# A change to a kernel

A Trainium2 kernel in raw Bass. Each change is traced through the code before it is run; then its result is given, and at the end why.

## The inputs

From the reference program:

~~~python
D_MODEL = 1024
BATCH = 1
SEQ = 1024
DEPTH = 1
DEC_BATCH = 8
DEC_SEQ = 8
PAST_LEN = 4096
PAGE_SIZE = 128
BRANCH_WIDTH = 512
N_BRANCH = 3
A_HEADS = 8
A_NOPE = 64
A_ROPE = 32
A_QK = A_NOPE + A_ROPE
A_VDIM = BRANCH_WIDTH // A_HEADS
KV_LORA = 256
Q_LORA = 384
ROPE_BASE = 10000.0
Q_BLOCK = 128
B_HEADS = 8
B_EXPAND = 128
B_VDIM = BRANCH_WIDTH // B_HEADS
B_FDIM = B_HEADS * B_EXPAND
HGRN_CHUNK = 32
N_MEM = 256
C_HEADS = 4
C_HDIM = BRANCH_WIDTH // C_HEADS
EPS = 1e-6
SPLITS = (Q_LORA, KV_LORA, A_ROPE, BRANCH_WIDTH, B_FDIM, B_FDIM, BRANCH_WIDTH, BRANCH_WIDTH,
          BRANCH_WIDTH, BRANCH_WIDTH, N_BRANCH * D_MODEL)
D_IN = sum(SPLITS)
kernel_name = "hybrid_mla_hgrn2_memxattn_gated_step"
_drawn_inputs = setup_inputs
def setup_inputs(seed: int = 0) -> dict:
    key = jax.random.key(seed)
    ks = jax.random.split(key, 24)
    f32 = jnp.float32
    n_pages = PAST_LEN // PAGE_SIZE
    n_used = DEC_BATCH * n_pages
    n_phys = n_used + n_used // 4
    def nrm(k, shape, sc):
        return jax.random.normal(k, shape, f32) * sc
    def gain(k, shape):
        return 1.0 + 0.1 * jax.random.normal(k, shape, f32)
    page_table = jax.random.permutation(ks[5], n_phys)[:n_used].reshape(DEC_BATCH, n_pages).astype(jnp.int32)
    return {
        "x_prompt": nrm(ks[0], (BATCH, SEQ, D_MODEL), 1.0),
        "x_sample": nrm(ks[1], (DEC_BATCH, DEC_SEQ, D_MODEL), 1.0),
        "mem_prompt": nrm(ks[2], (BATCH, N_MEM, D_MODEL), 1.0),
        "cache_kv_latent": nrm(ks[3], (DEPTH, n_phys, PAGE_SIZE, KV_LORA), 1.0),
        "cache_k_rope": nrm(ks[4], (DEPTH, n_phys, PAGE_SIZE, A_ROPE), 1.0),
        "page_table": page_table,
        "state_hgrn": nrm(ks[6], (DEPTH, DEC_BATCH, B_HEADS, B_EXPAND, B_VDIM), 0.5),
        "cache_mem_k": nrm(ks[7], (DEPTH, DEC_BATCH, N_MEM, C_HEADS, C_HDIM), 1.0),
        "cache_mem_v": nrm(ks[8], (DEPTH, DEC_BATCH, N_MEM, C_HEADS, C_HDIM), 1.0),
        "g_norm": gain(ks[9], (DEPTH, D_MODEL)),
        "w_in": nrm(ks[10], (DEPTH, D_MODEL, D_IN), D_MODEL ** -0.5),
        "g_q_lora": gain(ks[11], (DEPTH, Q_LORA)),
        "w_uq": nrm(ks[12], (DEPTH, Q_LORA, A_HEADS, A_QK), Q_LORA ** -0.5),
        "g_kv_lora": gain(ks[13], (DEPTH, KV_LORA)),
        "w_uk": nrm(ks[14], (DEPTH, KV_LORA, A_HEADS, A_NOPE), KV_LORA ** -0.5),
        "w_uv": nrm(ks[15], (DEPTH, KV_LORA, A_HEADS, A_VDIM), KV_LORA ** -0.5),
        "lb_logits": nrm(ks[16], (DEPTH + 1, B_FDIM), 1.0),
        "g_hgrn_out": gain(ks[17], (DEPTH, B_VDIM)),
        "g_mem_norm": gain(ks[18], (DEPTH, D_MODEL)),
        "w_mem_kv": nrm(ks[19], (DEPTH, D_MODEL, 2 * BRANCH_WIDTH), D_MODEL ** -0.5),
        "w_branch": nrm(ks[20], (DEPTH, N_BRANCH, BRANCH_WIDTH, D_MODEL), BRANCH_WIDTH ** -0.5),
        "w_out": nrm(ks[21], (DEPTH, D_MODEL, D_MODEL), D_MODEL ** -0.5),
        "g_final": gain(ks[22], (D_MODEL,)),
    }
def setup_inputs(seed=0):
    import zlib
    import numpy as np
    out = dict(_drawn_inputs(seed))
    spreads = {}
    factors = {'cache_kv_latent': 6.839,
     'cache_k_rope': 8.0,
     'g_q_lora': 8.0,
     'cache_mem_k': 5.263,
     'cache_mem_v': 4.138}
    for name, (base, spread) in spreads.items():
        noise = np.random.default_rng([zlib.crc32(name.encode()), seed]).standard_normal(out[name].shape)
        drawn = base * np.exp(spread * noise) if base else spread * noise
        out[name] = __import__('jax').numpy.asarray(drawn.astype(out[name].dtype))
    for name, factor in factors.items():
        out[name] = (out[name] * factor).astype(out[name].dtype)
    return out
~~~

## The kernel

This version passes the check below. Parts that the changes do not touch are left out, as marked.

~~~python
from contextlib import ExitStack
import concourse.bass as bass
from concourse import mybir
F32 = mybir.dt.float32
F32R = mybir.dt.float32r
I32 = mybir.dt.int32
BF16 = mybir.dt.bfloat16
ALU = mybir.AluOpType
ACT = mybir.ActivationFunctionType
AX = mybir.AxisListType
D = 1024
DC = D // 128
# ... lines 13 to 40 left out
def build(nc, x_prompt, x_sample, mem_prompt, lat_pool, rope_pool, page_table, state_in, mem_k, mem_v,
# ... lines 42 to 45 left out
    with ctx:
# ... lines 47 to 57 left out
        sems = []
        def sem(name):
            sems.append(nc.alloc_semaphore(name))
            return sems[-1]
# ... lines 62 to 250 left out
        with nc.Block() as block:
            @block.sync
            def _(sp):
                def tokens(i):
                    src, rows = tiles[i]
                    if FREED[i] is not None:
# ... lines 257 to 296 left out
            def _(pool):
                pool.dma_start(ones, c_ones).then_inc(s_const, 16)
                pool.dma_start(causal, c_causal).then_inc(s_const, 16)
                pool.dma_start(quadrant, c_quadrant).then_inc(s_const, 16)
                with nc.allow_non_contiguous_dma(reason="gains, a few words per partition"):
                    pool.dma_start(gq, g_q.rearrange("a (c p) -> p (a c)", p=128)).then_inc(s_const, 16)
                    pool.dma_start(gkv, g_kv.rearrange("a (c p) -> p (a c)", p=128)).then_inc(s_const, 16)
                    for half in range(2):
                        pool.dma_start(gho[64 * half:64 * half + 64, :], g_ho.rearrange("a v -> v a"))\
                            .then_inc(s_const, 16)
                for i in range(TILES + 1):
                    rows = tiles[i][1]
                    pool.wait_ge(s_hh, i + 1)
                    nc.gpsimd.tensor_tensor(hLow[:, :, 128 * i:128 * i + rows], raws[i % 2][:, :, 0:rows],
                                            hFirst[:, :, 128 * i:128 * i + rows].bitcast(F32), ALU.subtract).then_inc(s_hl, 1)
                pool.wait_ge(s_const, 16 * CONSTS)
                for n in range(2):
                    pool.wait_ge(s_gh, n + 1)
                    nc.gpsimd.tensor_tensor(gateLowR[n], gateRaw[n], gateHighR[n].bitcast(F32), ALU.subtract).then_inc(s_gl, 1)
# ... lines 316 to 700 left out
        with nc.Block() as block:
            @block.sync
            def _(sp):
                for i in range(TILES + 1):
                    rows = 128 if i < TILES else TN
                    sp.wait_ge(s_nt_ev[i % 2], i // 2 + 1)
                    if i < TILES:
                        lat, pe_ = lat_p[0, 0, 128 * i:128 * i + 128, :], rope_p[0, 0, 128 * i:128 * i + 128, :]
                    else:
                        lat, pe_ = (a[0].rearrange("b t c -> (b t) c") for a in (lat_s, rope_s))
                    sp.dma_start(lat, natural[i][0:rows, 0:KVL]).then_inc(s_st, 16)
                    sp.dma_start(pe_, natural[i][0:rows, KVL:KVL + ROPE]).then_inc(s_st, 16)
                for n in range(2):
                    sp.dma_start(flat(zLowR[n]).bitcast(F32), zD[1][:, n, :]).then_inc(s_hr, 16)
                for n in range(2, HA):
                    sp.wait_ge(s_u, UNITS * (n // 2 - 1) + WEIGHTS_USED)
                    head_weights(sp, n)
                sp.wait_ge(s_u, UNITS * PAIRS3)
                sp.wait_ge(s_s, LAST_PAIR)
                sp.wait_ge(s_qrot, HA)
                for c in range(DC):
                    sp.dma_start(hHighR[c].bitcast(F32), hD[:, c, :]).then_inc(s_hr, 16)
                for n in range(2):
                    sp.dma_start(flat((zHighR[0], secondHighR)[n]).bitcast(F32), zD[0][:, n, :]).then_inc(s_hr, 16)
                sp.wait_ge(s_hr, 16 * (DC + 4))
# ... lines 726 to 990 left out
        with nc.Block() as block:
            @block.sync
            def _(sp):
                for n in range(2, ITEMS4):
                    if n >= 3:
                        sp.wait_ge(s_zc, n - 2)
                    gate_weights(sp, n)
                sp.wait_ge(s_hf, 1)
                for b in range(R4):
                    request_keys(sp, b)
            @block.vector
            def _(dve):
                def weights(n):
                    dve.wait_ge(s_z[n % 3], 16 * (n // 3 + 1))
                    if n >= 3:
                        dve.wait_ge(s_zc, n - 2)
                    masked(flat(zHigh[n % 3]), flat(zLow[n % 3])).then_inc(s_zm, 1)
                for n in range(2, ITEMS4):
                    weights(n)
                    if 6 <= n < 10:
                        i = n - 6
                        dve.wait_ge(s_ze, 4)
                        nc.vector.tensor_tensor(gate[:, i, 0:TP], oT[:, i, :], gate[:, i, 0:TP], ALU.mult)
            @block.gpsimd
            def _(pool):
                def weights(n):
                    pool.wait_ge(s_zm, n - 1)
                    nc.gpsimd.tensor_tensor(flat(zLowR[n % 3]), flat(zLow[n % 3]), flat(zHigh[n % 3]), ALU.subtract)\
                        .then_inc(s_zl, 1)
                for n in range(2, ITEMS4):
                    weights(n)
            @block.scalar
            def _(act):
                def weights(n):
                    act.wait_ge(s_zl, n - 1)
                    nc.scalar.copy(flat(zHighR[n % 3]), flat(zHigh[n % 3])).then_inc(s_zh, 1)
                for n in range(ITEMS4):
                    if n + 2 < ITEMS4:
                        weights(n + 2)
                    act.wait_ge(s_zc, n + 1)
                    for x, src in zip(token_pieces(out4[n]), spans(4 * (n % 2))):
                        if 8 <= n < 12:
                            ins = nc.scalar.activation(x, src, ACT.Copy, scale=SCALE_C)
                        else:
                            ins = nc.scalar.activation(x, src, ACT.Silu)
                    ins.then_inc(s_ze, 1)
            @block.tensor
            def _(pe):
                for n in range(ITEMS4):
                    if n >= 2:
                        pe.wait_ge(s_zh, n - 1)
                    if n >= 2:
                        pe.wait_ge(s_ze, n - 1)
                    for c in range(DC):
                        low, high = hLowR[c], hHighR[c]
                        w_high, w_low = secondHighR if n == 1 else zHighR[n % 3], zLowR[n % 3]
                        for part, (w, x) in enumerate(((w_high, high), (w_high, low), (w_low, high))):
                            for s, (t0, tn) in enumerate(TOKEN_SPANS):
                                mm = nc.tensor.matmul(bank(4 * (n % 2) + s, n=tn), w[:, c, :], x[:, t0:t0 + tn],
                                                      start=c == 0 and part == 0, stop=c == DC - 1 and part == 2)
                        if n == ITEMS4 - 1 and c == KEYS_OVER - 1:
                            mm.then_inc(s_hf, 1)
                    mm.then_inc(s_zc, 1)
        work = Arena(base, WORDS)
        LSLOTS = 6
# ... lines 1056 to 1092 left out
        s_mk5 = [sem(f"new_mask_loaded{i}") for i in range(2)]
        s_kv = [sem(f"group_gathered{i}") for i in range(LSLOTS)]
        s_vs = [sem(f"value_slab_loaded{i}") for i in range(4)]
        s_im0 = sem("first_value_high_masked")
        s_il0 = sem("first_value_low_ready")
        s_ih0 = sem("first_value_split")
        s_rq = sem("pair_operands_ready")
        def rope_queries(b):
            return qPe[:, b, :, :].rearrange("p h t -> p (h t)")
        def operands(p):
            for a in range(2):
                nc.gpsimd.tensor_tensor(qpx[p % 2][:, a], rope_queries(2 * p + a).unsqueeze(1).to_broadcast([128, 4, HS]),
                                        quadrant.unsqueeze(2).to_broadcast([128, 4, HS]), ALU.mult).then_inc(s_rq, 1)
        def gather(pool, j):
            p, g, slot = j // G, j % G, j % LSLOTS
            for a in range(2):
                rows = rows_of_page[:, G * (2 * p + a) + g:G * (2 * p + a) + g + 1]
                pool.indirect_dma_start(out=lat[slot][:, a, :], out_offset=None, in_=lat_rows,
                                        in_offset=bass.IndirectOffsetOnAxis(ap=rows, axis=0)).then_inc(s_kv[slot], 16)
                pool.indirect_dma_start(out=rop[slot][:, a, :], out_offset=None, in_=rope_rows,
                                        in_offset=bass.IndirectOffsetOnAxis(ap=rows, axis=0)).then_inc(s_kv[slot], 16)
# ... lines 1114 to 1123 left out
        on = work.take(BW)
# ... lines 1125 to 1159 left out
        with nc.Block() as block:
            @block.sync
            def _(sp):
                for a in range(2):
                    sp.dma_start(maskNew[0][HS * a:HS * a + HS], c_new[:, a:4:2, :]).then_inc(s_mk5[0], 16)
                for b in range(R4):
                    sp.dma_start(memV[:, b], mem_v[0, b].rearrange("(j p) h e -> p j (h e)", p=128)).then_inc(s_mv[b], 16)
                sp.wait_ge(s_kt, 2 * HC)
                for b in range(R4, NB):
                    request_keys(sp, b)
                sp.wait_ge(s_no, 1)
                for b in range(R4, NB):
                    i = b % R4
                    sp.dma_start(memV[:, i], mem_v[0, b].rearrange("(j p) h e -> p j (h e)", p=128)).then_inc(s_mv[i], 16)
            @block.scalar
            def _(act):
# ... lines 1176 to 1188 left out
                for n in range(NQ):
# ... lines 1190 to 1196 left out
                    if unit_at(n) is not None:
# ... lines 1198 to 1208 left out
            def _(pool):
                nc.gpsimd.memset(qx, 0.0).then_inc(s_qx0, 1)
                gather(pool, 0)
                operands(0)
                pool.wait_ge(s_kt, UNITS)
                gather(pool, 1)
                gather(pool, 2)
# ... lines 1216 to 1271 left out
            def _(pe):
# ... lines 1273 to 1285 left out
                def attend(h):
                    if h:
                        pe.wait_ge(s_cg, h)
                    pe.wait_ge(s_cte, TILES * h + TILES)
                    for s in range(2):
                        for c in range(2):
                            mm = nc.tensor.matmul(bank(s), mvNat[:, c, 128 * h:128 * h + 128],
                                                  pcT[:, h % 2, c, 512 * s:512 * s + 512], start=c == 0, stop=c == 1)
                    mm.then_inc(s_co, 1)
                def turn_keys(u):
                    q, h, r = u // 8, u % 8 // 2, u % 2
                    if u:
                        pe.wait_ge(s_kte, u)
                    for x in range(2):
                        i = 2 * r + x
                        if h == 0:
                            pe.wait_ge(s_mk[i], 16 * (q + 1))
                        for c in range(2):
                            mm = nc.tensor.transpose(bank(5, at=256 * x + 128 * c, n=128),
                                                     memK[:, i, c, 128 * h:128 * h + 128], ident)
                    mm.then_inc(s_kt, 1)
                def new_scores(v):
                    q, h = v // HC, v % HC
                    pe.wait_ge(s_kte, 2 * v + 2)
                    if v == 0:
                        pe.wait_ge(s_qx, HC)
                    for i in range(R4):
                        mm = nc.tensor.matmul(bank(7 - q, 32, 0, M, 32 * i), qx[:, h, R4 * q + i, :], kTn[:, h % 2, i, :],
                                              start=h == 0, stop=h == HC - 1)
                    mm.then_inc(s_su, 1)
                def new_tokens(n, q):
                    first = at_step(q, "attend")
                    if n == at_step(q, "turn"):
                        pe.wait_ge(s_np, q + 1)
                        for c in range(2):
                            mm = nc.tensor.transpose(bank(7 - q, at=128 * c, n=128), pn[:, 128 * c:128 * c + 128], ident)
                        mm.then_inc(s_nt6, 1)
                    elif first <= n < first + 2:
                        if n == first:
                            pe.wait_ge(s_nte, q + 1)
                        two = (2 * (n - first), 2 * (n - first) + 1)
                        for i in two:
                            pe.wait_ge(s_mv[i], 16 * (q + 1))
                        for c in range(2):
                            for i in two:
                                mm = nc.tensor.matmul(bank(7 - q, 32, 0, 512, 32 * i), pnT[:, c, 32 * i:32 * i + 32],
                                                      memV[:, i, c, :], start=c == 0, stop=c == 1, skip_group_check=True)
                        if n > first:
                            mm.then_inc(s_no, 1)
                    elif n == at_step(q, "output"):
                        pe.wait_ge(s_noe, q + 1)
                        for h in range(HC):
                            mm = nc.tensor.transpose(bank(7 - q, at=128 * h, n=128), on[:, 128 * h:128 * h + 128], ident)
                        mm.then_inc(s_nf, 1)
                for n in range(NQ):
                    h, j = n // TILES, n % TILES
                    scores(n)
                    if n >= 2:
                        turn(n - 2)
                    if h and j == 1:
                        attend(h - 1)
                    ahead, u = unit_at(n - 1), unit_at(n)
                    if ahead is not None and ahead % 2:
                        new_scores(ahead // 2)
                    if u is not None:
                        turn_keys(u)
                    for q in range(2):
                        new_tokens(n, q)
# ... lines 1354 to 1359 stand in the diff
        s_lv = sem("second_request_evacuated")
        s_sc = sem("step_scored")
        s_ns5 = sem("new_scores_masked")
        s_gm = sem("step_maximum")
        s_nm = sem("running_maximum")
        s_ex = sem("step_exponentials")
        s_al = sem("step_rescale")
        s_ls = sem("running_sum")
        s_pt5 = sem("step_probabilities_turned")
        s_pe5 = sem("step_probabilities_evacuated")
        s_pv = sem("step_attended")
        s_ac = sem("step_accumulated")
        s_ri5 = sem("pair_sum_inverted")
        s_or = sem("pair_normalised")
        s_ot = sem("pair_turned")
        s_ol = sem("pair_latent_kept")
        s_fin5 = sem("new_tokens_attended")
        s_g5 = sem("new_tokens_gated")
        FIRST_SPLITS = [STEPS - 9, STEPS - 5]
        def latent_queries(b, c):
            return qLat[:, c, b, :, :].rearrange("p h t -> p (h t)")
        def pair_of(k):
            return k // (G + 1)
        def is_new(k):
            return k % (G + 1) == 0
        def group_of(k):
            return G * pair_of(k) + k % (G + 1) - 1
        def groups_before(k):
            return G * pair_of(k) + max(k % (G + 1) - 1, 0)
        def is_last(k):
            return k % (G + 1) == G
        spill = nc.dram_tensor("spill", [128, 8, T], F32, kind="Internal").ap()
        s_spill = sem("branches_in_dram")
        s_an = sem("new_attention_gates_kept")
        s_hb = sem("h_high_back")
        h_high_at = [gate_at + (c if c < 4 else c + 4) * T for c in range(DC)]
        hHigh8R = [rounded(f"h_high_again{c}", at, 1, T)[:, 0, :] for c, at in enumerate(h_high_at)]
        with nc.Block() as block:
            @block.sync
            def _(sp):
                for a in range(2):
                    sp.dma_start(maskNew[1][HS * a:HS * a + HS], c_new[:, 4 + a::2, :]).then_inc(s_mk5[1], 16)
                sp.dma_start(wv_all, w_uv[0].rearrange("(c p) h v -> p c h v", p=128)).then_inc(s_wv, 16)
                for i in range(4):
                    sp.dma_start(vslab[:, 2 * i:2 * i + 2, :], w_cols[:, 2 * i:2 * i + 2, C_I:C_I + 512]).then_inc(s_vs[i], 16)
                sp.wait_ge(s_pv, 9)
                sp.dma_start(spill[:, 4:8, :], gate[:, 8:12, :]).then_inc(s_spill, 16)
                sp.dma_start(spill[:, 0:4, 0:TP], gate[:, 0:4, 0:TP]).then_inc(s_spill, 16)
                sp.wait_ge(s_an, 1)
                sp.wait_ge(s_spill, 32)
                for c in range(DC):
                    sp.dma_start(hHigh8R[c].bitcast(F32), hD[:, c, :]).then_inc(s_hb, 16)
                sp.wait_ge(s_g5, 1)
                sp.dma_start(spill[:, 0:4, TP:T], aNew).then_inc(s_spill, 16)
                sp.wait_ge(s_hb, 16 * DC)
                for i in range(4):
# ... lines 1416 to 1421 stand in the diff
                        if p >= 2:
                            pool.wait_ge(s_sc, (G + 1) * (p - 1))
                        operands(p)
                    if j >= LSLOTS:
                        old = j - LSLOTS
                        pool.wait_ge(s_pv, (G + 1) * (old // G) + old % G + 2)
                    gather(pool, j)
            @block.scalar
            def _(act):
                for k in range(STEPS + 1):
                    if k - 1 in FIRST_SPLITS:
                        i = FIRST_SPLITS.index(k - 1)
                        act.wait_ge(s_il0, i + 1)
                        nc.scalar.copy(vHighR[i], vHigh[i]).then_inc(s_ih0, 1)
                    if k < STEPS:
                        act.wait_ge(s_nm, k + 1)
                        act.wait_ge(s_sc, k + 1)
                        if k >= 2:
                            act.wait_ge(s_pt5, k - 1)
                        if is_new(k):
                            act.wait_ge(s_ns5, pair_of(k) + 1)
                            nc.scalar.activation(prob[k % 2][:, 0:TN], newScore, ACT.Exp, bias=nmax5[:, k:k + 1],
                                                 accum_out=gsum[:, k:k + 1]).then_inc(s_ex, 1)
                        else:
                            nc.scalar.activation(prob[k % 2], bank(4 + k % 2), ACT.Exp, bias=nmax5[:, k:k + 1],
                                                 accum_out=gsum[:, k:k + 1]).then_inc(s_ex, 1)
                            nc.scalar.activation(alpha[:, k:k + 1], nmax5[:, k - 1:k], ACT.Exp, bias=nmax5[:, k:k + 1],
                                                 scale=-1.0).then_inc(s_al, 1)
                    if k + 1 < STEPS and not is_new(k + 1):
                        j = group_of(k + 1)
                        for c in range(2):
                            act.wait_ge(s_t, 5 * j + c + 1)
                            nc.scalar.copy(latT[:, 0, c, :], bank(c)).then_inc(s_la, 1)
                        act.wait_ge(s_t, 5 * j + 5)
                        nc.scalar.copy(ropT.rearrange("p a t -> p (a t)"), bank(0, n=256)).then_inc(s_la, 1)
            @block.vector
            def _(dve):
                def maximum(k):
                    dve.wait_ge(s_sc, k + 1)
                    if is_new(k):
                        p = pair_of(k)
                        if p:
                            dve.wait_ge(s_ex, k)
                        dve.wait_ge(s_mk5[p // 2], 32)
                        nc.vector.tensor_tensor(newScore, bank(4 + k % 2, n=TN), maskNew[p // 2][:, p % 2, :], ALU.add).then_inc(s_ns5, 1)
                        dve.wait_ge(s_ns5, p + 1)
                        nc.vector.tensor_reduce(nmax5[:, k:k + 1], newScore, AX.X, ALU.max, negate=True).then_inc(s_nm, 1)
                    else:
                        nc.vector.tensor_reduce(ngmax[:, k:k + 1], bank(4 + k % 2), AX.X, ALU.max, negate=True)\
                            .then_inc(s_gm, 1)
                        dve.wait_ge(s_gm, groups_before(k) + 1)
                        nc.vector.tensor_tensor(nmax5[:, k:k + 1], nmax5[:, k - 1:k], ngmax[:, k:k + 1], ALU.min)\
                            .then_inc(s_nm, 1)
                def sums(k):
                    dve.wait_ge(s_ex, k + 1)
                    if is_new(k):
                        nc.vector.tensor_copy(lsum[:, k:k + 1], gsum[:, k:k + 1]).then_inc(s_ls, 1)
                    else:
                        dve.wait_ge(s_al, groups_before(k) + 1)
                        dve.wait_ge(s_ls, k)
                        nc.vector.scalar_tensor_tensor(lsum[:, k:k + 1], lsum[:, k - 1:k], alpha[:, k:k + 1],
                                                       gsum[:, k:k + 1], ALU.mult, ALU.add).then_inc(s_ls, 1)
                def accumulate(k):
                    dve.wait_ge(s_pv, k + 1)
                    if k:
                        dve.wait_ge(s_ac, k)
                    if is_new(k):
                        if pair_of(k):
# ... lines 1490 to 1509 left out
                for k in range(STEPS + 2):
                    if k in FIRST_SPLITS:
                        i = FIRST_SPLITS.index(k)
                        dve.wait_ge(s_vs[i], 16)
                        v = vslab[:, 2 * i:2 * i + 2, :]
                        masked(vHigh[i], v).then_inc(s_im0, 1)
                        dve.wait_ge(s_im0, i + 1)
                        nc.vector.tensor_tensor(vLowR[i], v, vHigh[i], ALU.subtract).then_inc(s_il0, 1)
# ... lines 1518 to 1545 left out
            def _(pe):
                def turn(k):
                    j = group_of(k)
                    slot = j % LSLOTS
                    pe.wait_ge(s_kv[slot], 64 * (j // LSLOTS) + 64)
# ... lines 1551 to 1560 left out
                def scored(k):
# ... lines 1562 to 1570 left out
                            mm = nc.tensor.matmul(bank(out, HS, n=TN, r0=HS * a), rope_queries(2 * p + a)[0:ROPE],
                                                  kpeNewT[0:ROPE, :], start=False, stop=True, skip_group_check=True)
                        mm.then_inc(s_sc, 1)
                        return
                    j = group_of(k)
                    pe.wait_ge(s_la, 3 * j + 3)
                    pe.wait_ge(s_lv, 2 * j + 2)
                    for c in range(2):
                        for a in range(2):
                            nc.tensor.matmul(bank(out, HS, r0=HS * a), latent_queries(2 * p + a, c), latT[:, a, c, :],
                                             start=c == 0, stop=False, skip_group_check=True)
                    pe.wait_ge(s_rq, 2 * p + 2)
                    for i in range(4):
                        for a in range(2):
                            mm = nc.tensor.matmul(bank(out, HS, 128 * i, 128, HS * a), qpx[p % 2][:, a, i, :], ropT[:, a, :],
                                                  start=False, stop=i == 3, skip_group_check=True)
                    mm.then_inc(s_sc, 1)
                def turn_probabilities(k):
                    pe.wait_ge(s_ex, k + 1)
                    if k:
                        pe.wait_ge(s_pe5, k)
                    if k >= 2 and is_last(k - 2):
                        pe.wait_ge(s_ol, 2 * pair_of(k - 2) + 2)
                    if is_new(k):
                        mm = nc.tensor.transpose(bank(6, TN, n=2 * HS), prob[k % 2][:, 0:TN], ident)
                    else:
                        for i in range(4):
                            mm = nc.tensor.transpose(bank(6, at=128 * i, n=128), prob[k % 2][:, 128 * i:128 * i + 128], ident)
                    mm.then_inc(s_pt5, 1)
                def attend(k):
                    pe.wait_ge(s_pe5, k + 1)
                    if k:
                        pe.wait_ge(s_ac, k)
                    pt = probT5[k % 2]
                    if is_new(k):
                        for a in range(2):
                            mm = nc.tensor.matmul(bank(7, HS, n=KVL, r0=HS * a), pt[0:TN, 0, HS * a:HS * a + HS], newNat[0:TN, :],
                                                  start=True, stop=True, skip_group_check=True)
                    else:
                        slot = group_of(k) % LSLOTS
                        for i in range(4):
                            for a in range(2):
                                mm = nc.tensor.matmul(bank(7, HS, n=KVL, r0=HS * a), pt[:, i, HS * a:HS * a + HS],
                                                      lat[slot][:, a, KVL * i:KVL * i + KVL], start=i == 0, stop=i == 3,
                                                      skip_group_check=True)
                    mm.then_inc(s_pv, 1)
                def turn_pair(p):
                    pe.wait_ge(s_or, p + 1)
                    pe.wait_ge(s_pe5, (G + 1) * (p + 1) + (1 if p + 1 < PAIRS else 0))
                    for c in range(2):
                        mm = nc.tensor.transpose(bank(6, at=128 * c, n=128), oRow[:, 128 * c:128 * c + 128], ident)
                    mm.then_inc(s_ot, 1)
                for k in range(STEPS + 2):
                    if k < STEPS:
                        scored(k)
                    if 1 <= k <= STEPS:
                        turn_probabilities(k - 1)
                    if k + 1 < STEPS and not is_new(k + 1):
                        turn(k + 1)
                    if 1 <= k <= STEPS:
                        attend(k - 1)
                    if k >= 2 and is_last(k - 2):
                        turn_pair(pair_of(k - 2))
                pe.wait_ge(s_ol, NB)
                pe.wait_ge(s_wv, 16)
                for h in range(HA):
                    for c in range(2):
                        mm = nc.tensor.matmul(bank(0, VA, TN * (h // 2), TN, 64 * (h % 2)), wv_all[:, c, h, :],
# ... lines 1639 to 1649 stand in the diff
        vB = work.take(TILES + 1, BW)
        masks = work.take(4, 128).bitcast(I32)
        maskC = work.take(6, HALFTOK)
        lbv = work.take(HB)
        lbc = work.take(HB)
        vmask = work.take(NB)
        blockOnes = work.take(128)
        att0 = work.take(TILES, 128)
        attS = work.take(TN)
        sAll = work.take(TILES + 1, VB)
        s0 = work.take(NB, VB)
        work.at = -(-work.at // 8) * 8
        wfq_at = work.at
        wfq = work.take(2, DC, 128)
        after_common = work.at
        wfq_high_at = -(-qlat_at // 8) * 8
        spare = Arena(wfq_high_at, base)
        wfqHigh = spare.take(2, DC, 128)
        wfqLowR = [rounded(f"recurrence_weights_low{a}", wfq_at + a * DC * 128, DC, 128) for a in range(2)]
        wfqHighR = [rounded(f"recurrence_weights_high{a}", wfq_high_at + a * DC * 128, DC, 128) for a in range(2)]
        s_qm = sem("recurrence_weight_high_masked")
        s_qlw = sem("recurrence_weight_low_ready")
        s_qh = sem("recurrence_weight_split")
        lg = work.take(2, HB)
        lt = work.take(6, HB)
        maskRows = work.take(6, 128).bitcast(I32)
        assert work.at <= vs_at
        vN = nc.dram_tensor("values", [TP, BW], F32, kind="Internal").ap()
        vD = nc.dram_tensor("values_by_level", [128, 7, CP, BW], F32, kind="Internal").ap()
        s_vd = sem("values_in_dram")
        s_vq = sem("level_values_in_dram")
        s_mr = sem("level_mask_rows_loaded")
        s_l7 = sem("recurrence_constants_loaded")
        s_wfq = [sem(f"recurrence_weights_loaded_{x}") for x in ("decay", "query")]
        s_im = sem("value_stage_high_masked")
        s_il = sem("value_stage_low_ready")
        s_ih = sem("value_stage_split")
        s_vp = sem("recurrence_values_projected")
        s_ve = sem("recurrence_values_evacuated")
        s_lm = sem("floor_shifted")
        s_le = sem("floor_exponentials")
        s_v7 = sem("vector_chain7")
        with nc.Block() as block:
            @block.sync
            def _(sp):
                sp.dma_start(masks, c_levels[:, 0:4, :]).then_inc(s_l7, 16)
                with nc.allow_non_contiguous_dma(reason="forget logits, 16 words per partition"):
                    sp.dma_start(lg, lb_logits.rearrange("a (h p) -> p a h", p=128)).then_inc(s_l7, 16)
                sp.dma_start(vmask[0:TN], c_vmask).then_inc(s_l7, 16)
                for lv in range(1, 7):
                    m = 1 << (lv - 1)
                    rows = c_levels[:, lv, :].rearrange("(b s r) t -> s b r t", s=2, r=m)[0]
                    for parity in range(2):
                        sp.dma_start(maskRows[64 * parity:64 * parity + 64, lv - 1, :], rows).then_inc(s_mr, 16)
                for a, c0 in enumerate((C_F, C_QB)):
                    sp.dma_start(wfq[:, a], w_cols[:, :, c0:c0 + 128]).then_inc(s_wfq[a], 16)
                for i in range(TILES):
# ... lines 1707 to 1712 stand in the diff
                    act.wait_ge(s_il, i - 1)
                    nc.scalar.copy(vHighR[i], vHigh[i]).then_inc(s_ih, 1)
                act.wait_ge(s_lm, 2)
                nc.scalar.activation(lt[:, 1:3, :], lt[:, 1:3, :], ACT.Exp).then_inc(s_le, 1)
                for a in range(2):
                    act.wait_ge(s_qlw, a + 1)
                    nc.scalar.copy(flat(wfqHighR[a]), flat(wfqHigh[:, a])).then_inc(s_qh, 1)
                for i in range(TILES + 1):
                    rows = 128 if i < TILES else TN
                    act.wait_ge(s_vp, i + 1)
                    nc.scalar.copy(vB[0:rows, i, :], bank(i % 8, rows)).then_inc(s_ve, 1)
            @block.vector
            def _(dve):
                chain = Chain(dve, s_v7)
                for i in (2, 3):
                    masked(vHigh[i], vslab[:, 2 * i:2 * i + 2, :]).then_inc(s_im, 1)
                    dve.wait_ge(s_im, i - 1)
                    nc.vector.tensor_tensor(vLowR[i], vslab[:, 2 * i:2 * i + 2, :], vHigh[i], ALU.subtract).then_inc(s_il, 1)
                for t in (att0, attS, sAll, blockOnes):
                    chain.link(nc.vector.memset(t, 0.0))
                for a in range(2):
                    chain.link(nc.vector.memset(blockOnes[64 * a:64 * a + 64, 64 * a:64 * a + 64], 1.0))
                dve.wait_ge(s_mr, 16 * 12)
                for lv in range(1, 7):
                    m = 1 << (lv - 1)
                    rows = maskRows[:, lv - 1, :].rearrange("p (b s r) -> p b s r", s=2, r=m)[:, :, 1, :]
                    chain.link(nc.vector.tensor_copy(maskC[:, lv - 1, :].rearrange("p (b r) -> p b r", r=m), rows))
                dve.wait_ge(s_l7, 48)
                chain.link(nc.vector.tensor_tensor(lt[:, 0, :], lg[:, 0, :], lg[:, 1, :], ALU.max))
                for a in range(2):
                    nc.vector.tensor_tensor(lt[:, 1 + a, :], lg[:, a, :], lt[:, 0, :], ALU.subtract).then_inc(s_lm, 1)
                dve.wait_ge(s_le, 1)
                chain.link(nc.vector.tensor_tensor(lt[:, 3, :], lt[:, 1, :], lt[:, 2, :], ALU.add))
                chain.link(nc.vector.reciprocal(lt[:, 3, :], lt[:, 3, :]))
                chain.link(nc.vector.tensor_tensor(lt[:, 1, :], lt[:, 1, :], lt[:, 3, :], ALU.mult))
                chain.link(nc.vector.tensor_tensor(lt[:, 2, :], lt[:, 2, :], lt[:, 3, :], ALU.mult))
                chain.link(nc.vector.tensor_tensor(lt[:, 4, :], lt[:, 1, :], lt[:, 2, :], ALU.add))
                chain.link(nc.vector.tensor_tensor(lbv, lt[:, 4, :], lt[:, 1, :], ALU.subtract))
                nc.vector.tensor_scalar(lbc, lbv, -1.0, 1.0, ALU.mult, ALU.add).then_inc(s_v7, 1)
                for a in range(2):
                    dve.wait_ge(s_wfq[a], 16)
                    masked(flat(wfqHigh[:, a]), flat(wfq[:, a])).then_inc(s_qm, 1)
                    dve.wait_ge(s_qm, a + 1)
                    nc.vector.tensor_tensor(flat(wfqLowR[a]), flat(wfq[:, a]), flat(wfqHigh[:, a]), ALU.subtract)\
                        .then_inc(s_qlw, 1)
            @block.tensor
            def _(pe):
                def products(c, i):
                    rows = 128 if i < TILES else TN
                    t = slice(128 * i, 128 * i + rows)
                    high, low = vHighR[c // 2][:, c % 2, :], vLowR[c // 2][:, c % 2, :]
                    for part, (x, w) in enumerate(((hHigh8R[c], high), (hLowR[c], high), (hHigh8R[c], low))):
                        mm = nc.tensor.matmul(bank(i % 8, rows), x[:, t], w, start=c == 0 and part == 0,
                                              stop=c == DC - 1 and part == 2)
                    return mm
                for c in range(DC):
                    if c >= 4:
                        pe.wait_ge(s_ih, c // 2 - 1)
                    for i in range(TILES):
                        mm = products(c, i)
                        if c == DC - 1:
                            mm.then_inc(s_vp, 1)
                pe.wait_ge(s_ve, 1)
                for c in range(DC):
                    mm = products(c, TILES)
                mm.then_inc(s_vp, 1)
        work = Arena(after_common, WORDS)
        fT = [work.take(T) for _ in range(2)]
# ... lines 1781 to 1853 left out
        with nc.Block() as block:
# ... lines 1855 to 1884 left out
            def _(pool):
                def left_rows(j, lv):
                    m = 1 << (lv - 1)
                    return vN[128 * j:128 * j + 128, :].rearrange("(b s r) c -> s b r c", s=2, r=m)[0]
                pool.wait_ge(s_vd, 16 * TILES)
                for lv in range(1, 8):
                    for j in range(TILES):
                        a = j % 2
                        pool.dma_start(vP[0][64 * a:64 * a + 64, lv - 1, j // 2, :], left_rows(j, lv)[:, :, 0:VB])\
                            .then_inc(s_vpl[0], 16)
                for j in range(TILES):
                    for lv in range(1, 8):
                        a = j % 2
                        pool.dma_start(vD[64 * a:64 * a + 64, lv - 1, j // 2, :], left_rows(j, lv)).then_inc(s_vq, 16)
                pool.wait_ge(s_vq, 16 * 7 * TILES)
                for n in range(1, HB):
                    if n >= 2:
                        pool.wait_ge(s_av, n - 1)
                    pool.dma_start(vP[n % 2].rearrange("p l j v -> p (l j) v"),
                                   vD[:, :, :, VB * n:VB * n + VB].rearrange("p l j v -> p (l j) v")).then_inc(s_vpl[n % 2], 16)
            @block.scalar
            def _(act):
# ... lines 1907 to 1935 left out
                for n in range(HB + 1):
# ... lines 1937 to 1946 left out
                    if runs:
                        weights(n, 1)
                        gather_left(h, 3)
                        if norm_pair(n) is not None:
# ... lines 1951 to 1987 left out
            def _(dve):
# ... lines 1989 to 2071 left out
                for n in range(1, HB + 1):
                    h, p = n - 1, norm_pair(n)
                    for lv in range(8):
# ... lines 2075 to 2091 left out
                        if p is not None:
# ... lines 2093 to 2111 left out
            def _(pe):
# ... lines 2113 to 2232 left out
                for n in range(1, HB + 1):
# ... lines 2234 to 2239 left out
                    for lv in range(8):
                        if lv == 2 and norm_pair(n) is not None:
# ... lines 2242 to 2251 left out
                        if lv == 4 and norm_pair(n) is not None:
# ... lines 2253 to 2398 left out
        with nc.Block() as block:
            @block.sync
            def _(sp):
# ... lines 2402 to 2419 left out
                sp.wait_ge(s_spill, 48)
# ... lines 2421 to 2820 left out
def kernel(**inputs):
# ... lines 2822 to 2827 left out
    for name, a in [(n, inputs[n]) for n in _INS] + list(constants().items()):
        a = _np.ascontiguousarray(a)
        arrays[f"in_{name}"] = a
        args.append(nc.dram_tensor(f"in_{name}", a.shape, _mybir.dt.from_np(a.dtype), kind="ExternalInput").ap())
    for i, shape in enumerate(_OUTS):
        args.append(nc.dram_tensor(f"out_{i}", shape, _mybir.dt.float32, kind="ExternalOutput").ap())
# ... lines 2834 to 2836 left out
~~~

## The check

Each version is built for the chip and then run in the instruction-level simulator with its race detector on. The run must end, and the outputs must be finite and agree with the reference within bounds. A version can fail by a data race, a semaphore race, a deadlock, NaN or inf, wrong values, a read of memory that it has not written, or a refusal by the build. The simulator fills memory that was never written with NaN and refuses most reads of bytes that still belong to an earlier tile.

## Change 1, to the kernel above

~~~diff
--- before.py
+++ after.py
@@ -1354,6 +1354,8 @@
                 turn(NQ - 2)
                 turn(NQ - 1)
                 attend(HC - 1)
+        KEPT = s_mk5 + s_kv + s_vs + [s_im0, s_il0, s_ih0, s_rq]
+        finished = [s for s in sems if s not in KEPT]
         s_wv = sem("value_weights_loaded")
         s_t = sem("group_bank_turned")
         s_la = sem("first_request_evacuated")
@@ -1416,6 +1418,7 @@
                     sp.wait_ge(s_vs[i], 16)
             @block.gpsimd
             def _(pool):
+                nc.clear_and_free_semaphores(finished)
                 for j in range(3, G * PAIRS):
                     if j % G == 4 and j // G + 1 < PAIRS:
                         p = j // G + 1
@@ -1639,11 +1642,7 @@
                                               oLat[:, c, h, :, :].rearrange("p b t -> p (b t)"),
                                               start=c == 0, stop=c == 1, skip_group_check=True)
                 mm.then_inc(s_fin5, 1)
-        nc.clear_and_free_semaphores([s for s in sems if s is not s_spill])
-        with nc.Block() as block:
-            @block.sync
-            def _(sp):
-                sp.nop()
+        finished_paged = [s for s in sems if s not in finished and s is not s_spill]
         HALFTOK = 64
         CP = TILES // 2
         work = Arena(base, WORDS)
@@ -1707,6 +1706,9 @@
                     sp.wait_ge(s_ve, i + 1)
                     sp.dma_start(vN[128 * i:128 * i + 128, :], vB[:, i, :]).then_inc(s_vd, 16)
                 sp.wait_ge(s_l7, 48)
+            @block.gpsimd
+            def _(pool):
+                nc.clear_and_free_semaphores(finished_paged)
             @block.scalar
             def _(act):
                 for i in (2, 3):
~~~

### Trace

1. The hunks, in order.
   - Hunk 1: before `s_wv` is created, `KEPT = s_mk5 + s_kv + s_vs + [s_im0, s_il0, s_ih0, s_rq]` is formed, and `finished` is every other semaphore made so far.
   - Hunk 2: the paged block's gpsimd stream begins with a clear and free of `finished`.
   - Hunk 3: the clear of everything but `s_spill` and the nop block go. `finished_paged` is formed instead.
   - Hunk 4: the value block gains a gpsimd stream that clears `finished_paged`.
   - No buffer, bank or shape changes.

2. Does the paged block still use a member of `finished`?
   - Sync: `s_mk5[1]`, `s_wv`, `s_vs`, `s_pv`, `s_spill`, `s_an`, `s_hb`, `s_g5`.
   - Pool: `s_sc`, `s_pv`, `s_kv`, `s_rq`.
   - Scalar: `s_il0`, `s_ih0`, `s_nm`, `s_sc`, `s_pt5`, `s_ns5`, `s_ex`, `s_al`, `s_t`, `s_la`.
   - Vector: `s_mk5`, `s_vs`, `s_im0`, `s_il0`, `s_gm`, `s_ls`, `s_ac` and others of this phase.
   - Tensor: `s_kv`, `s_lv`, `s_rq`, `s_pe5`, `s_ol`, `s_or`, `s_ot`, `s_wv`, `s_fin5` and others of this phase.
   - Each is in `KEPT` or created after `finished` was computed. Parts of the vector and tensor streams are left out and cannot be checked.

3. Values carried into the paged block.
   - The previous block calls `gather(pool, 0)`, `gather(pool, 1)` and `gather(pool, 2)`. Each adds 4 × 16 = 64 to its `s_kv[slot]`.
   - PE then waits for `64 * (j // LSLOTS) + 64`: 64 for j = 0 and 128 for j = 6 in slot 0. All six `s_kv` are kept.
   - `operands(0)` gives `s_rq` 2, and pair 0 waits for `2 * 0 + 2`; it is kept.
   - `maskNew[0]` brings `s_mk5[0]` to 32, awaited by the vector engine; it is kept. No carried count is lost.

4. Can a DMA still increment a member of `finished` when it is cleared?
   - In the block before, PE waits for `s_mv[i]` at 16 and then 32, and for `s_mk[i]` at `16 * (q + 1)` with q up to 1. These cover both loads per slot.
   - `s_hr` is awaited at `16 * (DC + 4)`, and `s_const` at `16 * CONSTS`. The final wait on the `s_st` stores is not printed. The old clear needed such a wait too, and the printed paged streams contain none, so no printed line places one there.

5. Is the clear ordered against engines still in the earlier block?
   - It is first in the pool stream of a new `nc.Block()`. The old global clear stood just after a block without added waits, so it relied on the block's exit as a join.
   - Adjacent blocks here also hand arena memory to one another, for example `work = Arena(base, WORDS)`. The earlier waits precede the join, so the clear cannot overtake them.

6. Might clearing `finished` touch a kept id between its members?
   - The old call left out `s_spill` while clearing `s_an` and `s_hb`, created right after it, and semaphores before it. The later `sp.wait_ge(s_spill, 48)` still needs its 3 × 16, so the helper respects a hole.

7. Reuse of ids.
   - `finished` is freed while the paged pool stream is built, after all paged semaphores exist. The first semaphores able to take its ids are `s_qm` and those of the value phase, whose first use follows the paged block's end and hence the clear.
   - `finished_paged` is computed before `s_qm` is created, so it holds no value-phase name. Its ids are freed while the value block is built, after `s_v7`, and can be reused only by later creations.
   - The paged phase needs no more live semaphores than before. The value phase has the whole `finished` set to draw on, so the 256 semaphores on the core, of which some are reserved, give no new pressure.

8. Does the value block use anything in `finished_paged`?
   - Its printed waits are `s_l7`, `s_mr`, `s_wfq`, `s_im`, `s_il`, `s_le`, `s_lm`, `s_qm`, `s_qlw`, `s_vp`, `s_ve` and `s_ih`, all new; `s_im` and `s_im0` are distinct. `s_spill` is outside the list.
   - Asynchronous increments are done: sync waits for `s_hb` at `16 * DC` and each `s_vs[i]` at 16, PE for `s_wv`, vector for both `s_mk5`, and PE for every gather. Nothing lands late.

9. What went with the removed block?
   - It held only `sp.nop()` and gave a join after the old clear. The next clear touches no id live in the value block, so its own end serves later reuse.
   - Memory handover from paged to value operands such as `vB` and `masks` still has the paged block's exit. `hHigh8R` and `vslab` were awaited by sync before that exit.

10. Pool neighbours: in the paged block the clear stands before `gather(pool, 3)` and shares no semaphore with it. In the value block it stands alone.

11. The riskiest new access is the early clear of `finished`. It closes with `KEPT` holding `s_kv` and with step 6's hole. What remains is unprinted waits in the paged vector and tensor streams. The forecast is a pass.

Verdict before the run: it passes the check (chance of passing: 83 in 100).

### Result

The version passed the check.

## Why change 1 passed

A near version failed with a semaphore race:

~~~text
SemaphoreRace: DVE (I-9326) increments semaphore 100:recurrence_weight_high_masked from 0 to 1 but is not ordered after Pool (I-9236), which cleared it: on hardware the increment may land before that and be discarded.
~~~

From that version to this one:

~~~diff
--- before.py
+++ after.py
@@ -1643,4 +1643,5 @@
                                               start=c == 0, stop=c == 1, skip_group_check=True)
                 mm.then_inc(s_fin5, 1)
+        finished_paged = [s for s in sems if s not in finished and s is not s_spill]
         HALFTOK = 64
         CP = TILES // 2
@@ -1675,5 +1676,4 @@
         vN = nc.dram_tensor("values", [TP, BW], F32, kind="Internal").ap()
         vD = nc.dram_tensor("values_by_level", [128, 7, CP, BW], F32, kind="Internal").ap()
-        finished_paged = [s for s in sems if s not in finished and s is not s_spill]
         s_vd = sem("values_in_dram")
         s_vq = sem("level_values_in_dram")
~~~

The riskiest point is which names `finished_paged` holds, because the gpsimd stream of the value block clears them with no wait while the other engines already use that block's new semaphores.

In the passing version `finished_paged = [s for s in sems if s not in finished and s is not s_spill]` stands straight after the paged block, before `s_qm`, `s_qlw` and `s_qh` are created. A list comprehension is evaluated where it stands, so these names cannot be in it.

In the near version the same line stood after `vD`. By then `s_qm = sem("recurrence_weight_high_masked")` had been appended to `sems`, and the clear took it in. The vector engine increments it with `masked(flat(wfqHigh[:, a]), flat(wfq[:, a])).then_inc(s_qm, 1)`, and nothing in that block orders this after Pool's clear. The message names this: DVE I-9326 raises semaphore 100 but is not ordered after Pool I-9236, which cleared it. The rule, that an increment must be ordered after a clear, comes from the message.

The first clear holds likewise: `finished` is formed before `s_wv`, and `KEPT` spares `s_kv`, `s_rq`, `s_mk5` and the others whose counts or uses cross into the paged block. Each clear reaches only semaphores of completed blocks; the waits for their DMAs in those blocks and the block boundary before it give the order.

The trace in hindsight. Step 7 decided it: "`finished_paged` is computed before `s_qm` is created, so it holds no value-phase name." Step 8 checks the same set against the block's printed waits; it does not list `s_vd`, `s_qh` and `s_v7`, which the block increments and which are also created after `finished_paged`. Step 4 rested on an unprinted `s_st` wait, step 2 on vector and tensor lines left out, and steps 5 and 6 on inference about the block's join and the helper's treatment of a hole. The pass settles these for the checker: no race, lost count or late increment was reported. The chip was not run.

To carry over. When a semaphore clear moves into a block where other engines run, check where its list is evaluated against each `sem(...)` call, and that no name in it is used in that block or carries a count into it.
